# Neighbourhood attention phase: per-head-pair output staging, earlier value-tile loads and deferred output stores

A Trainium2 kernel in Tile, reviewed for correctness before it was run.

## The reference

~~~python
import jax, jax.numpy as jnp
from jax import lax
import numpy as np
D_MODEL = 1024
BATCH = 1
SEQ = 2048
DEPTH = 1
HEAD_DIM = 64
NA_HEADS = 8
NA_WIDTH = NA_HEADS * HEAD_DIM
GRID_W = 64
NA_ROWS_MAX = 8
NA_COLS = 16
SW_HEADS = 8
SW_KV_HEADS = 2
SW_GROUP = SW_HEADS // SW_KV_HEADS
SW_WIDTH = SW_HEADS * HEAD_DIM
SW_KV_WIDTH = SW_KV_HEADS * HEAD_DIM
SW_WINDOW = 128
SW_BLOCK = 128
MIX_WIDTH = NA_WIDTH + SW_WIDTH
IN_WIDTH = 3 * NA_WIDTH + SW_WIDTH + 2 * SW_KV_WIDTH
D_FF = 2816
CONV_W = 3
ROPE_THETA = 10000.0
EPS = 1e-6
NEG = -1e30
kernel_name = "hybrid_natten_swa_convffn_block"
def rmsnorm(x, g):
    xf = x.astype(jnp.float32)
    y = xf * lax.rsqrt(jnp.mean(xf * xf, axis=-1, keepdims=True) + EPS)
    return (y * g.astype(jnp.float32)).astype(x.dtype)
def rope(t, pos):
    half = HEAD_DIM // 2
    inv = ROPE_THETA ** (-jnp.arange(half, dtype=jnp.float32) / half)
    ang = pos.astype(jnp.float32)[:, None] * inv[None, :]
    cos = jnp.cos(ang)[None, :, None, :].astype(t.dtype)
    sin = jnp.sin(ang)[None, :, None, :].astype(t.dtype)
    t1, t2 = t[..., :half], t[..., half:]
    return jnp.concatenate([t1 * cos - t2 * sin, t2 * cos + t1 * sin], axis=-1)
def neighbourhood_attention(q, k, v, rpb):
    B, S = q.shape[0], q.shape[1]
    rows = S // GRID_W
    wr = min(NA_ROWS_MAX, rows)
    def grid(t):
        return t.reshape(B, rows, GRID_W, NA_HEADS, HEAD_DIM).transpose(0, 3, 1, 2, 4)
    r = jnp.arange(rows)
    rs = jnp.clip(r - wr // 2, 0, rows - wr)
    row_idx = rs[:, None] + jnp.arange(wr)[None, :]
    kb = jnp.take(grid(k), row_idx, axis=2).reshape(B, NA_HEADS, rows, wr * GRID_W, HEAD_DIM)
    vb = jnp.take(grid(v), row_idx, axis=2).reshape(B, NA_HEADS, rows, wr * GRID_W, HEAD_DIM)
    col = jnp.arange(GRID_W)
    cs = jnp.clip(col - NA_COLS // 2, 0, GRID_W - NA_COLS)
    col_ok = (col[None, :] >= cs[:, None]) & (col[None, :] < cs[:, None] + NA_COLS)
    dc = jnp.clip(col[None, :] - col[:, None] + NA_COLS - 1, 0, 2 * NA_COLS - 2)
    dr = row_idx - r[:, None] + NA_ROWS_MAX - 1
    bias = rpb[:, dr[:, None, :, None], dc[None, :, None, :]]
    bias = jnp.where(col_ok[None, None, :, None, :], bias.astype(jnp.float32), NEG)
    bias = bias.reshape(NA_HEADS, rows, GRID_W, wr * GRID_W)
    s = jnp.einsum('bhrqd,bhrkd->bhrqk', grid(q), kb,
                   preferred_element_type=jnp.float32) * (HEAD_DIM ** -0.5) + bias[None]
    p = jax.nn.softmax(s, axis=-1).astype(v.dtype)
    o = jnp.einsum('bhrqk,bhrkd->bhrqd', p, vb)
    return o.transpose(0, 2, 3, 1, 4).reshape(B, S, NA_WIDTH)
def window_sink_attention(q, k, v, sink):
    B, S = q.shape[0], q.shape[1]
    nb = S // SW_BLOCK
    qb = q.reshape(B, nb, SW_BLOCK, SW_KV_HEADS, SW_GROUP, HEAD_DIM)
    def band(t):
        tp = jnp.pad(t, ((0, 0), (SW_BLOCK, SW_BLOCK), (0, 0), (0, 0)))
        tp = tp.reshape(B, nb + 2, SW_BLOCK, SW_KV_HEADS, HEAD_DIM)
        return jnp.concatenate([tp[:, :-2], tp[:, 1:-1], tp[:, 2:]], axis=2)
    kw, vw = band(k), band(v)
    blk = jnp.arange(nb)[:, None] * SW_BLOCK
    qpos = blk + jnp.arange(SW_BLOCK)[None, :]
    kpos = blk - SW_BLOCK + jnp.arange(3 * SW_BLOCK)[None, :]
    ok = (jnp.abs(qpos[:, :, None] - kpos[:, None, :]) <= SW_WINDOW) \
        & ((kpos >= 0) & (kpos < S))[:, None, :]
    s = jnp.einsum('bnqhgd,bnkhd->bhgnqk', qb, kw,
                   preferred_element_type=jnp.float32) * (HEAD_DIM ** -0.5)
    s = jnp.where(ok[None, None, None], s, NEG)
    sk = sink.astype(jnp.float32).reshape(1, SW_KV_HEADS, SW_GROUP, 1, 1)
    m = jnp.maximum(jnp.max(s, axis=-1), sk)
    p = jnp.exp(s - m[..., None])
    den = jnp.sum(p, axis=-1) + jnp.exp(sk - m)
    p = (p / den[..., None]).astype(v.dtype)
    o = jnp.einsum('bhgnqk,bnkhd->bnqhgd', p, vw)
    return o.reshape(B, S, SW_WIDTH)
def setup_inputs(seed: int = 0) -> dict:
    key = jax.random.key(seed)
    ks = jax.random.split(key, 20)
    L, D = DEPTH, D_MODEL
    def nrm(k, shape, scale):
        return jax.random.normal(k, shape, jnp.float32) * scale
    return {
        "x": nrm(ks[0], (BATCH, SEQ, D), 1.0),
        "c": nrm(ks[1], (BATCH, D), 1.0),
        "w_ada": nrm(ks[2], (L, D, 6 * D), 0.5 * D ** -0.5),
        "b_ada": nrm(ks[3], (L, 6 * D), 0.02),
        "g_attn": 1.0 + nrm(ks[4], (L, D), 0.02),
        "w_in": nrm(ks[5], (L, D, IN_WIDTH), D ** -0.5),
        "na_rpb": nrm(ks[6], (L, NA_HEADS, 2 * NA_ROWS_MAX - 1, 2 * NA_COLS - 1), 0.1),
        "sw_sink": nrm(ks[7], (L, SW_HEADS), 0.5),
        "g_na_out": 1.0 + nrm(ks[8], (L, NA_WIDTH), 0.02),
        "g_sw_out": 1.0 + nrm(ks[9], (L, SW_WIDTH), 0.02),
        "w_out": nrm(ks[10], (L, MIX_WIDTH, D), MIX_WIDTH ** -0.5),
        "g_ffn": 1.0 + nrm(ks[11], (L, D), 0.02),
        "w_up": nrm(ks[12], (L, D, 2 * D_FF), D ** -0.5),
        "conv_w": nrm(ks[13], (L, CONV_W, D_FF), CONV_W ** -0.5),
        "conv_b": nrm(ks[14], (L, D_FF), 0.02),
        "w_down": nrm(ks[15], (L, D_FF, D), D_FF ** -0.5),
        "g_final": 1.0 + nrm(ks[16], (D,), 0.02),
    }
def reference(x, c, w_ada, b_ada, g_attn, w_in, na_rpb, sw_sink, g_na_out, g_sw_out,
              w_out, g_ffn, w_up, conv_w, conv_b, w_down, g_final):
    S = x.shape[1]
    pos = jnp.arange(S)
    splits = [NA_WIDTH, 2 * NA_WIDTH, 3 * NA_WIDTH, 3 * NA_WIDTH + SW_WIDTH,
              3 * NA_WIDTH + SW_WIDTH + SW_KV_WIDTH]
    for l in range(DEPTH):
        mod = jax.nn.silu(c) @ w_ada[l] + b_ada[l]
        shift_a, scale_a, gate_a, shift_f, scale_f, gate_f = [
            m[:, None, :] for m in jnp.split(mod, 6, axis=-1)]
        h = rmsnorm(x, g_attn[l]) * (1.0 + scale_a) + shift_a
        proj = h @ w_in[l]
        qa, ka, va, qb, kb, vb = jnp.split(proj, splits, axis=-1)
        Bn = x.shape[0]
        qa = qa.reshape(Bn, S, NA_HEADS, HEAD_DIM)
        ka = ka.reshape(Bn, S, NA_HEADS, HEAD_DIM)
        va = va.reshape(Bn, S, NA_HEADS, HEAD_DIM)
        qb = rope(qb.reshape(Bn, S, SW_HEADS, HEAD_DIM), pos)
        kb = rope(kb.reshape(Bn, S, SW_KV_HEADS, HEAD_DIM), pos)
        vb = vb.reshape(Bn, S, SW_KV_HEADS, HEAD_DIM)
        o_a = rmsnorm(neighbourhood_attention(qa, ka, va, na_rpb[l]), g_na_out[l])
        o_b = rmsnorm(window_sink_attention(qb, kb, vb, sw_sink[l]), g_sw_out[l])
        mix = jnp.concatenate([o_a, o_b], axis=-1) @ w_out[l]
        x = x + gate_a * mix
        h = rmsnorm(x, g_ffn[l]) * (1.0 + scale_f) + shift_f
        val, gt = jnp.split(h @ w_up[l], 2, axis=-1)
        gp = jnp.pad(gt, ((0, 0), (1, 1), (0, 0)))
        cw = conv_w[l]
        gc = gp[:, :-2] * cw[0] + gp[:, 1:-1] * cw[1] + gp[:, 2:] * cw[2] + conv_b[l]
        x = x + gate_f * ((jax.nn.silu(gc) * val) @ w_down[l])
    return rmsnorm(x, g_final)
_drawn_inputs = setup_inputs
def setup_inputs(seed=0):
    import zlib
    import numpy as np
    out = dict(_drawn_inputs(seed))
    spreads = {}
    factors = {'g_attn': 8.0,
     'na_rpb': 5.609,
     'sw_sink': 8.0,
     'g_na_out': 25.826,
     'g_sw_out': 24.909,
     'g_ffn': 8.0,
     'conv_b': 23.152,
     'g_final': 8.188}
    for name, (base, spread) in spreads.items():
        noise = np.random.default_rng([zlib.crc32(name.encode()), seed]).standard_normal(out[name].shape)
        drawn = base * np.exp(spread * noise) if base else spread * noise
        out[name] = __import__('jax').numpy.asarray(drawn.astype(out[name].dtype))
    for name, factor in factors.items():
        out[name] = (out[name] * factor).astype(out[name].dtype)
    return out
~~~

## The kernel before

This version passed the check below.

Parts that the change does not touch are left out, as marked.

~~~python
from contextlib import ExitStack
import concourse.bass as bass
import concourse.tile as tile
from concourse import mybir
from concourse._compat import with_exitstack
F32 = mybir.dt.float32
F32R = mybir.dt.float32r
I32 = mybir.dt.int32
AF = mybir.ActivationFunctionType
ALU = mybir.AluOpType
P = 128
S = 2048
D = 1024
KC = D // P
NT = S // P
NG = S // 512
HD = 64
NAH = 8
GW = 64
FF = 2816
NF = FF // P
EPS = 1e-6
BIG = 1e30
ROW0 = (0, 4, 12, 20)
ROWS = (12, 16, 16, 12)
CST = (0, 1, 3, 5)
SLOT = (0, 3, 7, 11)
COL0 = (0, 8, 24, 40)
COLS = (24, 32, 32, 24)
CSEG = (0, 1, 1, 2)
CW = (24, 32, 24)
NR = 23
COFF = (0, NR * 24, NR * 56)
TLEN = NR * 80
TROW = (0, 12, 12, 28)
RPB_PITCH = 47
# ... lines 37 to 62 left out
):
    nc = tc.nc
    PSUM = bass.MemoryType.PSUM
    DRAM = bass.MemoryType.DRAM
    V, A, G, T = nc.vector, nc.scalar, nc.gpsimd, nc.tensor
    cp = ctx.enter_context(tc.tile_pool(name="cp", bufs=1))
    dp = ctx.enter_context(tc.tile_pool(name="dp", bufs=1, space=DRAM))
    pad_right = ctx.enter_context(tc.tile_pool(name="pad_right", bufs=1, side="right"))
    pad_right.tile([P, 120], F32, tag="pad", name="pad_right")
# ... lines 72 to 76 left out
    def open_banks(ph, **counts):
        for use, n in counts.items():
            banks[use] = ph.enter_context(
                tc.tile_pool(name=nm("bank_" + use), bufs=n, space=PSUM, reuse_waits="tile")
            )
    def bank(use):
        return banks[use].tile([P, 512], F32, tag=use, name=nm(use))
# ... lines 84 to 87 left out
    def sb_pool(ph, name, bufs=1, side=None):
        return ph.enter_context(tc.tile_pool(name=name, bufs=bufs, side=side, reuse_waits="tile"))
# ... lines 90 to 104 left out
    ident = cp.tile([P, P], F32, tag="ident", name="ident")
    ones = cp.tile([P, P], F32, tag="ones", name="ones")
    rows_a = cp.tile([P, P], F32, tag="rows_a", name="rows_a")
    rows_b = cp.tile([P, P], F32, tag="rows_b", name="rows_b")
    def rows_of(ap):
        return ap.rearrange("o (r p) -> (o r) p", p=P)
    cols_a = cp.tile([P, 64], F32, tag="cols_a", name="cols_a")
    cols_b = cp.tile([P, 104], F32, tag="cols_b", name="cols_b")
    sc = cp.tile([P, KC], F32, tag="sc", name="sc")
    B_ADA, G_ATTN, G_FFN, G_MIX = 8, 56, 88, 96
    modc = cp.tile([P, 32], F32, tag="modc", name="modc")
    gate_a = cp.tile([P, D], F32, tag="gate_a", name="gate_a")
    gate_f_row = dp.tile([1, D], F32, tag="gate_f_row", name="gate_f_row")
    def rsqrt_steps(z, pool, ss, n, scale):
        v = [pool.tile([P, n], F32, tag=f"rs_v{i}", name=nm("rs_v")) for i in range(3)]
        V.tensor_scalar(v[0], ss, scale, EPS, op0=ALU.mult, op1=ALU.add)
        yield
        h = pool.tile([P, n], I32, tag="rs_h", name=nm("rs_h"))
# ... lines 123 to 127 left out
        t = pool.tile([P, n], F32, tag="rs_t", name=nm("rs_t"))
# ... lines 129 to 138 left out
    def rs_tile(pool, n):
        return pool.tile([P, n], F32, tag="rs_z", name=nm("rs_z"))
# ... lines 141 to 145 left out
    naq = dp.tile([512, 2, S], F32, tag="naq", name="naq")
    nak = dp.tile([512, S], F32, tag="nak", name="nak")
    nav = dp.tile([S, NAH * P], F32, tag="nav", name="nav")
    swq = dp.tile([NT, HD, 2, 2, 512], F32, tag="swq", name="swq")
    swk = dp.tile([HD, 2, 2, S], F32, tag="swk", name="swk")
    swv = dp.tile([S, 2 * P], F32, tag="swv", name="swv")
    b1u = dp.tile([P, TLEN], F32, tag="b1u", name="b1u")
    b1i = dp.tile([P, TLEN], F32, tag="b1i", name="b1i")
    nao = dp.tile([16, P, 512], F32, tag="nao", name="nao")
    x1d = [dp.tile([512, D], F32, tag=f"x1d{g}", name=f"x1d{g}") for g in range(NG)]
    x2d = dp.tile([S, 512], F32, tag="x2d", name="x2d")
    ffd = [
        [dp.tile([4, P, NF // 2, P], F32, tag=f"ffd{g}{i}", name=f"ffd{g}{i}") for i in range(2)] for g in range(NG)
# ... lines 159 to 168 left out
    def ln_tiles(xpool, nx, late=None):
        return [
            (late if late and t > 1 else xpool).tile(
                [P, D], F32, tag="big", name=nm("ln_x"), bufs=2 if late and t > 1 else nx
            )
            for t in range(4)
# ... lines 175 to 178 left out
    def ln_squares(pool, xt, ss=None, ts=range(4)):
        if ss is None:
            ss = pool.tile([P, 4], F32, tag="ln_ss", name=nm("ln_ss"))
        for t in ts:
            junk = pool.tile([P, D], mybir.dt.bfloat16, tag="ln_j", name=nm("ln_j"), bufs=1)
# ... lines 184 to 201 left out
    def ln_turn(pool, xt, hi, lo, a_col, s_col, nv=2, turned=None, act=0):
        turned = turned or {}
        for kc in range(KC):
            p = turned.pop(kc) if kc in turned else ln_tr(xt, kc)
            v = pool.tile([P, 512], F32, tag="ln_v", name=nm("ln_v"), bufs=nv)
# ... lines 207 to 211 left out
            A.copy(hi[:, kc, :], v)
            (V if kc % 2 and kc >= act else G).tensor_tensor(lo[:, kc, :], v, f(hi[:, kc, :]), op=ALU.subtract)
            yield
    def interleave(*parts):
# ... lines 216 to 222 left out
    with ExitStack() as ph:
# ... lines 224 to 227 left out
        hps = [hps[1], hps[2], hps[0]]
        ep = sb_pool(ph, "ep", 2)
        rope_t = ap.tile([P, NT, 96], F32, tag="rope", name="rope_t", bufs=1)
        def ada_tile(jb):
            return hps[2 if jb < 2 else 1].tile([P, KC, 512], F32, tag="hhi" if jb % 2 else "hlo", name=nm("ada_w"))
# ... lines 233 to 248 left out
        def acc_tile():
            return ep.tile([P, 512], F32, tag="ada_acc", name=nm("ada_acc"))
# ... lines 251 to 268 left out
        def ada_row(jb, dst=None):
# ... lines 270 to 272 left out
            bb = ep.tile([P, 512], F32, tag="ada_b", name=nm("ada_b"), bufs=1)
# ... lines 274 to 277 left out
        def turn_h(g, xt, **kw):
            hT[g] = tuple(hps[g % 3].tile([P, KC, 512], F32R, tag=t, name=nm(t)) for t in ("hhi", "hlo"))
            return ln_turn(ep, xt, *hT[g], 8, 0, **kw)
        def make_h(g, xt):
            interleave(turn_h(g, xt))
        def load_w_part(c0, n, kc, eng):
            raw = ap.tile([P, n], F32, tag="w_raw", name=nm("w_raw"), bufs=3)
            dma(raw, w_in2[kc * P : (kc + 1) * P, c0 : c0 + n])
            wh = wp.tile([P, n], F32R, tag="w_hi", name=nm("w_hi"))
            wl = wp.tile([P, n], F32R, tag="w_lo", name=nm("w_lo"))
# ... lines 288 to 300 left out
        def proj_T_steps(gs, ws, dst, scale, blocked=False):
            for g in gs:
# ... lines 303 to 305 left out
                for j in range(4):
# ... lines 307 to 309 left out
                    e = ap.tile([P, 2, 512], F32R, tag="ev", name=nm("ev"))
# ... lines 311 to 323 left out
        def proj_first(g, ws, dst, scale, evs=None):
            hi, lo = (t.rearrange("p k (i c j) -> p k c i j", c=4, j=16)[:, :, :, ::-1, :] for t in hT[g])
            ps = [mm_tile() for j in range(4)]
            for k in range(KC):
                for j in range(4):
                    wh, wl = (t[:, j * P : (j + 1) * P] for t in ws[k])
                    for i, (a, b) in enumerate(((wh, hi), (wh, lo), (wl, hi))):
                        T.matmul(ps[j], a, b[:, k], start=(k == 0 and i == 0), stop=(k == KC - 1 and i == 2))
                yield
            for j in range(4):
                if j:
                    yield
                e = evs[:, 2 * j : 2 * j + 2, :] if evs else ap.tile([P, 2, 512], F32R, tag="ev", name=nm("ev"))
                split_out(ps[j], e[:, 0, :], e[:, 1, :], scale)
                dma(dst[j * P : (j + 1) * P, :, g * 512 : (g + 1) * 512], e)
        def proj_v(gs, ws):
            for n in range(4 * gs[0], 4 * gs[-1] + 4):
                ps = proj_tile(n, ws, 512)
                e = ap.tile([P, NAH, 2, HD], F32R, tag="ev", name=nm("ev"))
                pv = ps.rearrange("p (h d) -> p h d", d=HD)
                split_out(pv, e[:, :, 0, :], e[:, :, 1, :], 1.0)
                dst = nav.rearrange("(r c y) e -> r y c e", c=GW, y=4)
                for y in range(2):
                    dma(dst[n // 2, 2 * (n % 2) + y], e[y * GW : (y + 1) * GW].rearrange("p h l d -> p (h l d)"))
        def rope(ps, n, nh):
            t = ps[:, : nh * HD].rearrange("p (h t e) -> p h t e", t=2, e=32)
            cos = rope_t[:, n, 0:32].unsqueeze(1).unsqueeze(1).broadcast_to([P, nh, 2, 32])
            ssn = rope_t[:, n, 32:96].rearrange("p (t e) -> p t e", t=2).unsqueeze(1).broadcast_to([P, nh, 2, 32])
            a = ap.tile([P, 512], F32, tag="ro_a", name=nm("ro_a"), bufs=1)
            b = ap.tile([P, 512], F32, tag="ro_b", name=nm("ro_b"), bufs=1)
            av = a[:, : nh * HD].rearrange("p (h t e) -> p h t e", t=2, e=32)
            bv = b[:, : nh * HD].rearrange("p (h t e) -> p h t e", t=2, e=32)
            V.tensor_tensor(av, t, cos, op=ALU.mult)
            V.tensor_tensor(bv, t[:, :, ::-1, :], ssn, op=ALU.mult)
            r = ap.tile([P, 512], F32, tag="ro_r", name=nm("ro_r"), bufs=3)
            G.tensor_tensor(r[:, : nh * HD], a[:, : nh * HD], b[:, : nh * HD], op=ALU.add)
            return r
        def swq_out(n, r):
# ... lines 362 to 364 left out
            e = ap.tile([P, 2, 512], F32R, tag="ev", name=nm("ev"))
            split_out(p, e[:, 0, :], e[:, 1, :], -0.125)
            for hh in range(2):
                dma(swq[n, :, :, hh, :], e[hh * HD : (hh + 1) * HD])
        def proj_swq(gs, ws):
            last = None
# ... lines 371 to 376 left out
        def swk_out(n, r, pk):
            T.transpose(pk[:, n % 4 * P : (n % 4 + 1) * P], r[:, :P], ident)
            if n % 4 == 3:
                g = n // 4
                e = ap.tile([P, 2, 512], F32R, tag="ev", name=nm("ev"))
                split_out(pk, e[:, 0, :], e[:, 1, :], 1.0)
                for i in range(2):
                    dma(swk[:, i, :, g * 512 : (g + 1) * 512], e[i * HD : (i + 1) * HD])
        def proj_swkv(gs, ws, swq_last):
            last = []
            for n in range(4 * gs[0], 4 * gs[-1] + 4):
                if n % 4 == 0:
                    pk = tr_tile()
                ps = proj_tile(n, ws, 256)
                last.append((n, rope(ps, n, 2), pk))
                e = ap.tile([P, 2, 2, HD], F32R, tag="ev2", name=nm("ev2"))
                split_out(ps[:, P : 2 * P].rearrange("p (h d) -> p h d", d=HD), e[:, :, 0, :], e[:, :, 1, :], 1.0)
                dma(swv[n * P : (n + 1) * P, :], e.rearrange("p h l d -> p (h l d)"))
                if swq_last:
# ... lines 396 to 401 left out
        def na_tables():
            raw = hps[1].tile([P, NR, 32], F32, tag="hhi", name="tb_raw")
# ... lines 404 to 406 left out
            for i, dd in enumerate((b1u, b1i)):
                m = hps[1].tile([P, TLEN], F32, tag="hlo", name=nm("tb_m"))
# ... lines 409 to 425 left out
        with tc.manual_schedule(engines={getattr(mybir.EngineType, e) for e in ("PE", "DVE", "Activation", "Pool", "SP")}):
            V.memset(ones, 1.0)
            A.activation(sc[:, 0:1], ones[:, 0:1], AF.Silu)
            xt = ln_tiles(ep, 4)
            ln_load(xt, x_rows(0), (0,))
            dma(ident, k_ident)
# ... lines 432 to 437 left out
            aw[0], aw[2] = ada_load(0), ada_load(2)
            ss = ln_squares(ep, xt, ts=(0, 1))
            p_ = tr_tile()
            T.transpose(p_[:, :64], rows_a[:64, :], ident[:64, :64])
            V.tensor_copy(cols_a, p_[:, :64])
            A.activation(sc, cols_a[:, 0:8], AF.Silu)
            ln_squares(ep, xt, ss, (2, 3))
            accs = [acc_tile(), acc_tile()]
            z = rs_tile(ep, 4)
            interleave(rsqrt_steps(z, ep, ss, 4, 1.0 / D), ada_steps(accs[0], aw[0]))
            ln_norm(ep, xt, ss, range(4), z)
            p_ = ada_turn(accs[:1])
            interleave(ada_steps(accs[1], aw[2]))
# ... lines 451 to 457 left out
            evs = hps[2].tile([P, KC, 512], F32R, tag="hhi", name="evs")
            first = proj_first(0, ws, naq, -0.125, evs)
            steps(turn, turn)
            ws.append(load_w_part(0, 512, 3, G))
            steps(turn, first, turn)
            aw[3] = ada_load(3)
            accs = [ada_acc(aw[i]) for i in (1, 3)]
            ws += [load_w_part(0, 512, k, G) for k in (4, 5)]
            x1 = hps[2].tile([P, KC, 512], F32, tag="hlo", name="ln_x1").rearrange("p (t a) b -> p t (a b)", t=4)
# ... lines 467 to 471 left out
            turned[5] = ln_tr(xt, 5)
            ws.append(load_w_part(0, 512, 6, G))
            ln_load(x1, x_rows(1), (2, 3))
            ss = ln_squares(ep, x1, ts=(0, 1))
            steps(first, turn, turn)
            ws.append(load_w_part(0, 512, 7, V))
            dma(rows_b[0:66], conv_w.rearrange("o k (r p) -> (o k r) p", p=P))
            dma(rows_b[66:88], rows_of(conv_b))
# ... lines 480 to 482 left out
            dma(rope_t, k_rope.rearrange("(n p) e -> p n e", p=P))
            ln_squares(ep, x1, ss, (2, 3))
            steps(turn)
            ln_norm(ep, x1, ss, (1, 3))
            steps(first, turn, first, first)
            turn = turn_h(1, x1)
            steps(turn, turn, first, turn)
            interleave(first)
            proj = proj_first(1, ws, naq, -0.125)
            x2 = ln_tiles(ep, 4)
            for _ in range(5):
                steps(turn, proj)
            ln_load(x2, x_rows(2))
            ss = ln_squares(ep, x2, ts=(0, 1))
            steps(proj)
            ln_squares(ep, x2, ss, (2, 3))
            interleave(turn, proj)
            p_ = tr_tile()
            T.transpose(p_[:, :104], rows_b[:104, :], ident[:104, :104])
            V.tensor_copy(cols_b, p_[:, :104])
        def norm_x(g):
            xt = ln_tiles(ep, 4)
            ln_load(xt, x_rows(g))
            ln_norm(ep, xt, ln_squares(ep, xt))
            return xt
        def pairs(it):
# ... lines 509 to 512 left out
        ws = load_w(512, 512)
        ln_norm(ep, x2, ss)
        interleave(proj_T_steps(gs, ws, nak, 1.0), turn_h(2, x2))
        proj_v(gs, load_w(1024, 512))
# ... lines 517 to 542 left out
    def sw_begin():
        sw["mask"] = mask = kp_.tile([P, 3 * P], F32, tag="mask", name="mask", bufs=1)
        dma(mask, k_swmask)
        sw["sk"] = sk = kp_.tile([P, 8], F32, tag="sk", name="sk", bufs=1)
        dma(sk, sw_sink.broadcast_to([P, 8]))
        sw["nsk"] = nsk = kp_.tile([P, 8], F32, tag="nsk", name="nsk", bufs=1)
        kp_.tile([P, 112], F32, tag="pad", name="pad_kp", bufs=1)
        sw["vsw"] = vsw = kp_.tile([P, NT, 2 * P], F32R, tag="vsw", name="vsw", bufs=1)
        for i in range(4):
            dma(vsw[:, 4 * i : 4 * i + 4, :], swv[i * 512 : (i + 1) * 512, :].rearrange("(n p) e -> p n e", p=P))
        kp_.tile([P, 80], F32, tag="pad2", name="pad_kp2", bufs=1)
    def sw_sinks():
        V.tensor_scalar(sw["nsk"], sw["sk"], -1.0, None, op0=ALU.mult)
    def sw_load(n):
        j0, j1 = max(n - 1, 0), min(n + 2, NT)
        nk = (j1 - j0) * P
        ta = kp_.tile([P, 2, 4, P], F32R, tag="ta", name=nm("ta"))
        dma(ta, swq[n].rearrange("d l h (j t) -> (d l) h j t", t=P))
        kw = kp_.tile([P, 2, 2, 3 * P], F32R, tag="kw", name=nm("kw"))
        for i in range(2):
            dma(kw[i::2, :, :, :nk], swk[:, :, :, j0 * P : j1 * P])
        return {
            "n": n, "j0": j0, "nj": j1 - j0, "ta": ta, "kw": kw,
            "sums": kp_.tile([P, 8], F32, tag="sums", name=nm("sums"), bufs=3),
            "nmx": kp_.tile([P, 8], F32, tag="nmx", name=nm("nmx"), bufs=3),
        }
    ss1 = cp.tile([P, NT], F32, tag="ss1", name="ss1")
    def load_wout(j):
        for kc in range(2 * (j % 4), 2 * (j % 4) + 2):
            cs = slice(j // 4 * 512, (j // 4 + 1) * 512)
            raw = lp.tile([P, 512], F32, tag="wo_raw", name=nm("wo_raw"), bufs=4)
            dma(raw, w_out2[kc * P : (kc + 1) * P, cs])
            gc = cols_b[:, G_MIX + kc : G_MIX + kc + 1]
            hi, lo = woh[:, kc, cs], wol[:, kc, cs]
            if kc % 2:
                G.tensor_scalar(raw, raw, gc, 1.0, op0=ALU.mult, op1=ALU.mult)
# ... lines 579 to 583 left out
    def sw_scores(u, hd):
# ... lines 585 to 592 left out
        st = sp_.tile([P, 512], F32, tag="st", name=nm("st"))
# ... lines 594 to 597 left out
        pe = sp_.tile([P, 512], F32, tag="pe", name=nm("pe"))
# ... lines 599 to 603 left out
    def sw_probs(u, hd):
# ... lines 605 to 609 left out
        if hd == 0:
            u["pt"] = [
                [pp_.tile([P, 14, P], F32R, tag=t, name=nm(t))[:, :12, :].rearrange("p (k e) q -> p k (e q)", e=4)
# ... lines 613 to 619 left out
    def sw_values(u, g):
        nj, j0 = u["nj"], u["j0"]
        po = bank("po")
        for k in range(nj):
            for i, pp in enumerate(u["pt"][g]):
                T.matmul(
                    po, sw["vsw"][:, j0 + k, g * P : (g + 1) * P], pp[:, k, :],
                    start=(k == 0 and i == 0), stop=(k == nj - 1 and i == 1),
                )
        u["ot"] = pp_.tile([P, 512], F32, tag="ot", name=nm("ot"))
        V.tensor_copy(u["ot"], po)
    def sw_out(u, g):
# ... lines 632 to 634 left out
        if g == 0:
            u["osw"] = lp.tile([P, 512], F32, tag="osw", name=nm("osw"))
        trv = tr.rearrange("p (b l d) -> p b l d", l=2, d=HD)
        t1 = pp_.tile([P, 4, HD], F32, tag="t1", name=nm("t1"))
        A.copy(t1, trv[:, :, 0, :])
        V.tensor_tensor(
            u["osw"][:, g * 256 : (g + 1) * 256].rearrange("p (b d) -> p b d", d=HD),
            trv[:, :, 1, :], t1, op=ALU.add,
        )
# ... lines 644 to 651 left out
    def row_squares(src, ss):
        junk = lq.tile([P, 512], mybir.dt.bfloat16, tag="junk", name=nm("junk"), bufs=1)
# ... lines 654 to 658 left out
    def na_mix(u):
        n = u["n"]
        nat = lp.tile([P, 512], F32, tag="nat", name=nm("nat"))
        for y in range(2):
            i = 7 - (2 * n + y) % 8
            b = n // 4
            dma(nat[y * GW : (y + 1) * GW, :], nao[4 * b : 4 * b + 4, 16 * i : 16 * i + 16, :])
        u["ss"] = wsp.tile([P, 2], F32, tag="ss", name=nm("ss"))
        row_squares(nat, u["ss"][:, 0:1])
        u["nat"] = nat
    def na_turned(u):
        u["mix"] = tuple(lq.tile([P, 8, P], F32R, tag=f"mix{i}", name=nm("mix")) for i in range(2))
        mix_part(u, 0, u["nat"])
    def sw_norm(u):
        osw = u["osw"]
        es = wsp.tile([P, 8], F32, tag="es", name=nm("es"))
# ... lines 675 to 678 left out
        on = lp.tile([P, 512], F32, tag="on", name=nm("on"))
        G.tensor_tensor(
            on.rearrange("p (h d) -> p h d", d=HD), osw.rearrange("p (h d) -> p h d", d=HD),
            es.unsqueeze(2).broadcast_to([P, 8, HD]), op=ALU.mult,
        )
        row_squares(on, u["ss"][:, 1:2])
        u["on"] = on
        unit_rows(u)
    def out_proj(u, q):
        n, hf = u["n"], q // 4
        cs = slice(hf * 512, (hf + 1) * 512)
        mh, ml = u["mix"]
        if q == 0:
            u["xt"] = lq.tile([P, D], F32, tag="xt", name=nm("xt"))
# ... lines 693 to 696 left out
        for k in (2 * (q % 4), 2 * (q % 4) + 1):
            for i, (a, b) in enumerate(((mh, woh), (mh, wol), (ml, woh))):
                T.matmul(ps, a[:, k, :], b[:, k, cs], start=(k == 0 and i == 0), stop=(k == 7 and i == 2))
        if q % 4 == 3:
            t = lq.tile([P, 512], F32, tag="gt", name=nm("gt"))
            V.tensor_tensor(t, ps, gate_a[:, cs], op=ALU.mult)
            (V if n == NT - 1 else G).tensor_tensor(xt[:, cs], xt[:, cs], t, op=ALU.add)
        if q == 7:
            dma(x1d[n // 4][n % 4 * P : (n % 4 + 1) * P, :], xt, A)
            junk = lq.tile([P, D], mybir.dt.bfloat16, tag="junk2", name=nm("junk"), bufs=1)
            A.activation(junk, xt, AF.Square, accum_out=ss1[:, n : n + 1])
    tl = []
    NC = 8
    WO_STEPS = (9, 11, 14, 16, 18, 20, 22, 24)
    def sw_step(i):
        if i < 8 * NT:
            if i % 8 == 0 and 0 < i < 8 * NT - 8:
                tl.append(sw_load(i // 8 + 1))
            sw_scores(tl[i // 8], i % 8)
        if i in WO_STEPS:
# ... lines 717 to 723 left out
        for g in range(2):
            for lag, fn in ((7, sw_values), (8, sw_out)):
                k = i - lag - 4 * g
                if k % 8 == 0 and 0 <= k // 8 < NT:
                    fn(tl[k // 8], g)
        for lag, fn in ((9, na_mix), (12, sw_norm), (16, na_turned)):
            k = i - lag
            if k % 8 == 0 and 0 <= k // 8 < NT:
                fn(tl[k // 8])
        k = i - 19
        if k % 8 == 0 and 0 <= k // 8 < NT:
            mix_part(tl[k // 8], 1, tl[k // 8]["on"])
    cph = ExitStack()
    open_banks(cph, mm=2, po=1, tr=3)
    with ExitStack() as ph:
        open_banks(ph, pn=1, bk=1)
        tp = sb_pool(ph, "tp")
        sp = sb_pool(ph, "sp", 2)
        qps = [None, sb_pool(ph, "qp1")]
        ep = sb_pool(ph, "ep_b", 3, side="right")
        qps[0] = sb_pool(ph, "qp0", side="right")
        onat = tp.tile([P, 16, 512], F32, tag="onat", name="onat")
        tabs = []
        for s in range(3):
            w = CW[s]
            tb = ep.tile([P, 40 * w], F32, tag=f"tab{s}", name=f"tab{s}", bufs=1)
            V.memset(tb[64:128, 8 * w : 12 * w], BIG)
            V.memset(tb[0:64, 28 * w : 32 * w], BIG)
            tabs.append(tb)
        def load_tab(h, s):
            tb, w = tabs[s], CW[s]
            def src(t, ni, row, n):
                return bass.AP(
# ... lines 757 to 768 left out
        def load_head(h):
            return tuple(qps[h % 2].tile([P, S], F32R, tag=t, name=nm(t)) for t in ("ta", "kh", "kl"))
        def load_part(h, j):
            hs = slice(h * HD, (h + 1) * HD)
            if j == 0:
                dma(qk[h][2], nak[hs, :].unsqueeze(1).broadcast_to([HD, 2, S]))
            else:
                dma(qk[h][0], naq[hs].rearrange("d l s -> (d l) s"))
        def split_keys(h, i, first=False):
            kh, kl = (t[:, i * 512 : (i + 1) * 512] for t in qk[h][1:])
            if first:
                A.copy(kh, f(kl))
            else:
                G.tensor_copy(kh, f(kl))
            (V if first else G).tensor_tensor(kl, f(kl), f(kh), op=ALU.subtract)
        def load_unit(h, cb, qk):
            w = COLS[cb]
            vt = ep.tile([P, 8, P], F32R, tag="vt", name=nm("vt"), bufs=3)
            src = nav[:, h * P : (h + 1) * P].rearrange("(r k) d -> k r d", k=4 * GW)
            dma(vt[: 4 * w], src[4 * COL0[cb] : 4 * (COL0[cb] + w)])
            return {
                "h": h, "cb": cb, "qk": qk, "vt": vt,
                "pth": pp_.tile([P, 14, P], F32R, tag="pth", name=nm("pth")),
                "ptl": pp_.tile([P, 14, P], F32R, tag="ptl", name=nm("ptl")),
                "sums": sp.tile([P, 4], F32, tag="sums", name=nm("sums"), bufs=6),
                "nmx": sp.tile([P, 4], F32, tag="nmx", name=nm("nmx"), bufs=4),
            }
        def na_scores(u, b):
            cb, (ta, kh, kl) = u["cb"], u["qk"]
            w = COLS[cb]
            ps = mm_tile()
            lq = ta[:, (4 * b + cb) * P : (4 * b + cb + 1) * P]
            for i, kk in enumerate((kh, kl)):
                T.matmul(
                    ps[:, : ROWS[b] * w], lq,
                    grid(kk)[:, ROW0[b] : ROW0[b] + ROWS[b], COL0[cb] : COL0[cb] + w],
                    start=(i == 0), stop=(i == 1),
                )
            u["ps", b] = ps
        def na_bias(u, b):
            cb = u["cb"]
            w = COLS[cb]
            n = ROWS[b] * w
            st = sp_.tile([P, 512], F32, tag="st", name=nm("st"))
            V.tensor_tensor_reduce(
                st[:, :n], u["ps", b][:, :n], tabs[CSEG[cb]][:, TROW[b] * w : TROW[b] * w + n],
                1.0, 3.0e38, ALU.add, ALU.min, u["nmx"][:, b : b + 1],
            )
            u["st", b] = st
        def na_exp(u, b):
            w = COLS[u["cb"]]
            n = ROWS[b] * w
            pe = sp_.tile([P, 512], F32, tag="pe", name=nm("pe"))
# ... lines 822 to 827 left out
        def na_turn(u, b):
            kp = 4 * COLS[u["cb"]]
            tr = tr_tile()
            for k in range(ROWS[b] // 4):
                T.transpose(tr[:kp, k * P : (k + 1) * P], u["pe", b][:, k * kp : (k + 1) * kp], ident)
            u["tr", b] = tr
        def na_part(u, b, low):
            kp = 4 * COLS[u["cb"]]
            nch = ROWS[b] // 4
            hi, lo = (u[t][:kp, SLOT[b] : SLOT[b] + nch, :] for t in ("pth", "ptl"))
# ... lines 838 to 842 left out
        def na_values(u, half):
            cb, vt = u["cb"], u["vt"]
            kp = 4 * COLS[cb]
            if half == 0:
                u["po"] = bank("pn" if cb % 2 else "po")
            po = u["po"]
            for r4 in (2 * half, 2 * half + 1):
                bs = [b for b in range(4) if CST[b] <= r4 < CST[b] + ROWS[b] // 4]
                sl = [SLOT[b] + r4 - CST[b] for b in bs]
                for pp in (u["pth"], u["ptl"]):
# ... lines 853 to 856 left out
                    T.matmul(
                        po[:, bs[0] * P : (bs[-1] + 1) * P], vt[:kp, r4, :], rhs,
                        start=(r4 == 0 and pp is u["pth"]), stop=(r4 == 7 and pp is u["ptl"]),
                        skip_group_check=True,
                    )
        def na_out(u, step):
            h, cb = u["h"], u["cb"]
            if step == 0:
                u["ot"] = pp_.tile([P, 512], F32, tag="ot", name=nm("ot"))
                if cb % 2:
                    A.copy(u["ot"], u["po"])
                else:
                    V.tensor_copy(u["ot"], u["po"])
            elif step == 1:
                u["bk"] = bank("bk")
                for b in range(4):
                    T.transpose(u["bk"][:, b * P : (b + 1) * P], u["ot"][:, b * P : (b + 1) * P], ident)
            elif step == 2:
                trv = u["bk"].rearrange("p (b l d) -> p b l d", l=2, d=HD)
                u["t1"] = pp_.tile([P, 4, HD], F32, tag="t1", name=nm("t1"))
                A.copy(u["t1"], trv[:, :, 0, :])
            else:
                trv = u["bk"].rearrange("p (b l d) -> p b l d", l=2, d=HD)
                t2 = sp.tile([P, 4, HD], F32, tag="t2", name=nm("t2"), bufs=2)
                V.tensor_tensor(t2, trv[:, :, 1, :], u["t1"], op=ALU.add)
                rs = sp.tile([P, 4], F32, tag="rs", name=nm("rs"))
                V.reciprocal(rs, u["sums"])
                G.tensor_tensor(
                    onat[:, cb : 16 : 4, h * HD : (h + 1) * HD], t2,
                    rs.unsqueeze(2).broadcast_to([P, 4, HD]), op=ALU.mult,
                )
        def na_store(u):
            h, cb = u["h"], u["cb"]
            if h == NAH - 1:
                n = slice(cb, 16, 4)
            elif h % 2 and cb == 3:
                n = slice(0, 16)
            else:
                return
            cs = slice((h - 1) * HD, (h + 1) * HD)
            dma(nao[n, :, cs].rearrange("n p e -> p n e"), onat[:, n, cs])
        nblk = 16 * NAH
        LOAD_STEPS = (1, 4)
        SPLIT_STEPS = (7, 8, 9, 10)
        units = []
        engines = {getattr(mybir.EngineType, e) for e in ("PE", "DVE", "Activation", "SP")}
        def at(k):
            return (units[k // 4], k % 4) if 0 <= k < nblk else None
        qk = {}
        def na_step(i):
            if i < nblk:
                h = i // 16
                if i == 0:
                    qk[0] = load_head(0)
                    for j in range(2):
                        load_part(0, j)
                    for j in range(4):
                        split_keys(0, j, first=True)
                    units.append(load_unit(0, 0, qk[0]))
                    load_tab(0, 0)
                    load_tab(0, 1)
                if i % 16 == 1:
                    load_tab(h, 2)
                if h + 1 < NAH:
                    if i % 16 == 1:
                        qk[h + 1] = load_head(h + 1)
                    if i % 16 in LOAD_STEPS:
                        load_part(h + 1, LOAD_STEPS.index(i % 16))
                    if i % 16 in SPLIT_STEPS:
                        split_keys(h + 1, SPLIT_STEPS.index(i % 16))
                if i % 4 == 3 and i + 1 < nblk:
                    units.append(load_unit((i + 1) // 16, (i + 1) // 4 % 4, qk[(i + 1) // 16]))
                if i % 16 == 5 and h + 1 < NAH:
                    load_tab(h + 1, 0)
                if i % 16 == 13 and h + 1 < NAH:
                    load_tab(h + 1, 1)
                if i == nblk - 11:
                    sw_begin()
                    tl.extend((sw_load(0), sw_load(1)))
                if i == nblk - 2:
                    sw_sinks()
                na_scores(*at(i))
# ... lines 939 to 943 left out
                na_bias(*at(i - 1))
            if at(i - 4):
                na_part(*at(i - 4), low=False)
            if at(i - 2):
                na_exp(*at(i - 2))
            if at(i - 5):
                na_part(*at(i - 5), low=True)
            for step in range(4):
                k = i - 11 - step
                if k >= 0 and k % 4 == 0 and k < nblk:
                    na_out(units[k // 4], step)
                    if step == 3:
                        na_store(units[k // 4])
        with tc.manual_schedule(engines=engines):
            for i in range(nblk):
                na_step(i)
        with tc.manual_schedule(engines={mybir.EngineType.PE}):
            for i in range(12):
                na_step(nblk + i)
                if i < NC:
                    sw_step(i)
    with ExitStack() as ph:
        open_banks(ph, op=2)
        wop = sb_pool(ph, "wop")
        lq = sb_pool(ph, "lq", 2)
        lp = sb_pool(ph, "lp", 2, side="right")
        wsp = sb_pool(ph, "sp2", 2, side="right")
        woh = wop.tile([P, 8, D], F32R, tag="woh", name="woh")
        wol = wop.tile([P, 8, D], F32R, tag="wol", name="wol")
# ... lines 973 to 977 left out
    with ExitStack() as ph:
# ... lines 979 to 985 left out
        lpr.tile([P, 32], F32, tag="pad", name="pad_lpr", bufs=1)
        h2 = []
        def turn(g, hp, xt, act=0):
            h2.append(
                tuple(hp.tile([P, KC, 512], F32R, tag=f"h2{i}{g}", name=f"h2{i}{g}") for i in "hl")
# ... lines 991 to 997 left out
        def load_up(c0, pool=None, eng=None):
            raw = (pool or lp).tile([P, KC, P], F32, tag="big", name=nm("up_raw"), bufs=6 if pool else 4)
            dma(raw, w_up2[:, c0 : c0 + P].rearrange("(k p) n -> p k n", p=P))
            wh = wp.tile([P, KC, P], F32R, tag="uw_h", name=nm("uw_h"))
            wl = wp.tile([P, KC, P], F32R, tag="uw_l", name=nm("uw_l"))
# ... lines 1003 to 1011 left out
        def up_gate(fc, pool=None, eng=None):
            return load_up(FF + fc * P, pool, eng), cvp.tile([P, S + 2], F32, tag="gt", name=nm("gt"))
# ... lines 1014 to 1020 left out
        def up_value(fc, gt):
            wv = load_up(fc * P)
            for g in range(NG):
                gc = cvp.tile([P, 512], F32, tag="gc", name=nm("gc"))
# ... lines 1025 to 1033 left out
                fo = cvp.tile([P, 512], F32, tag="fo", name=nm("fo"))
# ... lines 1035 to 1042 left out
        def gate_steps(w2, g):
            hi, lo = h2[g]
            for (wh, wl), gt in w2:
# ... lines 1046 to 1048 left out
                for k in range(KC):
                    for i, (a, b) in enumerate(((wh, hi), (wh, lo), (wl, hi))):
                        T.matmul(ps, a[:, k, :], b[:, k, :], start=(k == 0 and i == 0), stop=(k == KC - 1 and i == 2))
                    if k % 2:
                        yield
# ... lines 1054 to 1077 left out
    with ExitStack() as ph:
# ... lines 1079 to 1087 left out
        gate_f = cq.tile([P, D], F32, tag="gate_f", name="gate_f", bufs=1)
        gfin = cq.tile([P, D], F32, tag="gfin", name="gfin", bufs=1)
        ss2 = cq.tile([P, 2, NT], F32, tag="ss2", name="ss2", bufs=1)
        def load_ff(n, i):
            early = (2 * n + i) % 4 == 0
            fr, fh, fl = (
                pool.tile([P, 11, P], dt, tag=t, name=nm(t))
# ... lines 1095 to 1100 left out
        for hf in range(2):
            cs = slice(hf * 512, (hf + 1) * 512)
            ws = []
            for k in range(NF):
# ... lines 1105 to 1107 left out
                raw = rp.tile([P, 512], F32, tag="dn_raw", name=nm("dn_raw"))
                dma(raw, w_down2[k * P : (k + 1) * P, cs])
                i = (hf * NF + k) % 24
                wp = wpe if i < 8 else wpl
                wh = wp.tile([P, 512], F32R, tag="dw_h", name=nm("dw_h"))
                wl = wp.tile([P, 512], F32R, tag="dw_l", name=nm("dw_l"))
                A.copy(wh, raw)
                V.tensor_tensor(wl, raw, f(wh), op=ALU.subtract)
                ws.append((wh, wl))
            if hf == 0:
                dma(gate_f, gate_f_row.broadcast_to([P, D]))
            for n in range(NT):
                rw = slice(n * P, (n + 1) * P)
                ff = (load_ff(n, 0) if n else ff0) + load_ff(n, 1)
                x1 = lp.tile([P, 512], F32, tag="x1", name=nm("x1"))
                dma(x1, x1d[n // 4][n % 4 * P : (n % 4 + 1) * P, cs])
                ps = mm_tile()
                mm3(ps, 512, list(zip(ff, ws)))
                x2 = lp.tile([P, 512], F32, tag="x2", name=nm("x2"))
                V.tensor_tensor(x2, ps, gate_f[:, cs], op=ALU.mult)
                (V if n == NT - 1 else G).tensor_tensor(x2, x2, x1, op=ALU.add)
                A.activation(x1, x2, AF.Square, accum_out=ss2[:, hf, n : n + 1])
# ... lines 1130 to 1133 left out
                else:
                    xa = lp.tile([P, 512], F32, tag="xa", name=nm("xa"))
                    dma(xa, x2d[rw, :])
                    tot = lp.tile([P, 1], F32, tag="tot", name=nm("tot"))
# ... lines 1138 to 1140 left out
                    y = lp.tile([P, D], F32, tag="y", name=nm("y"), bufs=1)
# ... lines 1142 to 1144 left out
_INS = [
# ... lines 1146 to 1148 left out
_OUTS = [((1, S, D), "float32")]
def _shape_constants():
    import numpy as np
    ident = np.eye(P, dtype=np.float32)
    half = HD // 2
    inv = np.float32(10000.0) ** (-np.arange(half, dtype=np.float32) / np.float32(half))
    ang = np.arange(S, dtype=np.float32)[:, None] * inv[None, :]
    cos, sin = np.cos(ang), np.sin(ang)
    rope = np.concatenate([cos, -sin, sin], axis=1).astype(np.float32)
    mask = np.zeros((2, NAH, 16, TLEN), np.float32)
    for s in range(3):
        w = CW[s]
        seg = mask[..., COFF[s] : COFF[s] + NR * w].reshape(2, NAH, 16, NR, w)
        j = np.arange(16)[:, None]
        q = j + (0, 16, 48)[s]
        k = np.arange(w)[None, :] + (0, 8, 40)[s]
        cs = np.clip(q - 8, 0, GW - 16)
        bad = (k < cs) | (k >= cs + 16)
        dr = np.arange(NR) - 4
        seg[0] = np.where(bad[None, :, None, :], BIG, 0.0)
        seg[1] = np.where(bad[None, :, None, :] | ((dr < 3) | (dr > 10))[None, None, :, None], BIG, 0.0)
        mask[..., COFF[s] : COFF[s] + NR * w] = seg.reshape(2, NAH, 16, NR * w)
    d = np.arange(3 * P)[None, :] - P - np.arange(P)[:, None]
    swm = np.where(np.abs(d) <= 128, 0.0, BIG).astype(np.float32)
    return {"k_ident": ident, "k_rope": rope, "k_namask": mask.reshape(2, P, TLEN), "k_swmask": swm}
def kernel(**inputs):
# ... lines 1175 to 1186 left out
    for name, a in feed.items():
        arrays[f"in_{name}_dram"] = a
        args.append(nc.dram_tensor(f"in_{name}_dram", a.shape, _mybir.dt.from_np(a.dtype), kind="ExternalInput").ap())
    for i, (shape, dtype) in enumerate(_OUTS):
        dt = _mybir.dt.from_np(_np.dtype(dtype))
        args.append(nc.dram_tensor(f"out_{i}_dram", shape, dt, kind="ExternalOutput").ap())
# ... lines 1193 to 1197 left out
~~~

## The change

The full-width output staging tile of the neighbourhood-attention phase is replaced by one `[P, 16, 2 * HD]` tile per head pair, two in rotation, which frees 16 KiB per partition. Part of that room goes to five value buffers instead of three, and each value load from tile 2 on is issued one unit (four steps) earlier than before. Stores of the first three head pairs move to step `i - 20`, so that the in-order SP queue does not sit waiting on the GpSimd multiply. The last pair is still stored column block by column block, as soon as each is finished.

~~~diff
--- before.py
+++ after.py
@@ -741,9 +741,9 @@
         sp = sb_pool(ph, "sp", 2)
         qps = [None, sb_pool(ph, "qp1")]
         ep = sb_pool(ph, "ep_b", 3, side="right")
         qps[0] = sb_pool(ph, "qp0", side="right")
-        onat = tp.tile([P, 16, 512], F32, tag="onat", name="onat")
+        onat = {}
         tabs = []
         for s in range(3):
             w = CW[s]
             tb = ep.tile([P, 40 * w], F32, tag=f"tab{s}", name=f"tab{s}", bufs=1)
@@ -780,13 +780,17 @@
                 A.copy(kh, f(kl))
             else:
                 G.tensor_copy(kh, f(kl))
             (V if first else G).tensor_tensor(kl, f(kl), f(kh), op=ALU.subtract)
-        def load_unit(h, cb, qk):
+        def load_values(n):
+            h, cb = n // 4, n % 4
             w = COLS[cb]
-            vt = ep.tile([P, 8, P], F32R, tag="vt", name=nm("vt"), bufs=3)
+            vt = ep.tile([P, 8, P], F32R, tag="vt", name=nm("vt"), bufs=5)
             src = nav[:, h * P : (h + 1) * P].rearrange("(r k) d -> k r d", k=4 * GW)
             dma(vt[: 4 * w], src[4 * COL0[cb] : 4 * (COL0[cb] + w)])
+            vts.append(vt)
+        def load_unit(h, cb, qk):
+            vt = vts[4 * h + cb]
             return {
                 "h": h, "cb": cb, "qk": qk, "vt": vt,
                 "pth": pp_.tile([P, 14, P], F32R, tag="pth", name=nm("pth")),
                 "ptl": pp_.tile([P, 14, P], F32R, tag="ptl", name=nm("ptl")),
@@ -880,10 +884,12 @@
                 t2 = sp.tile([P, 4, HD], F32, tag="t2", name=nm("t2"), bufs=2)
                 V.tensor_tensor(t2, trv[:, :, 1, :], u["t1"], op=ALU.add)
                 rs = sp.tile([P, 4], F32, tag="rs", name=nm("rs"))
                 V.reciprocal(rs, u["sums"])
+                if h // 2 not in onat:
+                    onat[h // 2] = tp.tile([P, 16, 2 * HD], F32, tag="onat", name=nm("onat"), bufs=2)
                 G.tensor_tensor(
-                    onat[:, cb : 16 : 4, h * HD : (h + 1) * HD], t2,
+                    onat[h // 2][:, cb : 16 : 4, h % 2 * HD : (h % 2 + 1) * HD], t2,
                     rs.unsqueeze(2).broadcast_to([P, 4, HD]), op=ALU.mult,
                 )
         def na_store(u):
             h, cb = u["h"], u["cb"]
@@ -893,13 +899,13 @@
                 n = slice(0, 16)
             else:
                 return
             cs = slice((h - 1) * HD, (h + 1) * HD)
-            dma(nao[n, :, cs].rearrange("n p e -> p n e"), onat[:, n, cs])
+            dma(nao[n, :, cs].rearrange("n p e -> p n e"), onat[h // 2][:, n, :])
         nblk = 16 * NAH
         LOAD_STEPS = (1, 4)
         SPLIT_STEPS = (7, 8, 9, 10)
-        units = []
+        units, vts = [], []
         engines = {getattr(mybir.EngineType, e) for e in ("PE", "DVE", "Activation", "SP")}
         def at(k):
             return (units[k // 4], k % 4) if 0 <= k < nblk else None
         qk = {}
@@ -911,8 +917,9 @@
                     for j in range(2):
                         load_part(0, j)
                     for j in range(4):
                         split_keys(0, j, first=True)
+                    load_values(0)
                     units.append(load_unit(0, 0, qk[0]))
                     load_tab(0, 0)
                     load_tab(0, 1)
                 if i % 16 == 1:
@@ -923,8 +930,12 @@
                     if i % 16 in LOAD_STEPS:
                         load_part(h + 1, LOAD_STEPS.index(i % 16))
                     if i % 16 in SPLIT_STEPS:
                         split_keys(h + 1, SPLIT_STEPS.index(i % 16))
+                if i == 1:
+                    load_values(1)
+                if i % 4 == 3 and i + 5 < nblk:
+                    load_values(i // 4 + 2)
                 if i % 4 == 3 and i + 1 < nblk:
                     units.append(load_unit((i + 1) // 16, (i + 1) // 4 % 4, qk[(i + 1) // 16]))
                 if i % 16 == 5 and h + 1 < NAH:
                     load_tab(h + 1, 0)
@@ -951,10 +962,13 @@
             for step in range(4):
                 k = i - 11 - step
                 if k >= 0 and k % 4 == 0 and k < nblk:
                     na_out(units[k // 4], step)
-                    if step == 3:
+                    if step == 3 and units[k // 4]["h"] == NAH - 1:
                         na_store(units[k // 4])
+            k = i - 20
+            if k >= 0 and k % 4 == 0 and k < nblk - 16:
+                na_store(units[k // 4])
         with tc.manual_schedule(engines=engines):
             for i in range(nblk):
                 na_step(i)
         with tc.manual_schedule(engines={mybir.EngineType.PE}):
~~~

## The check

The check is the build for the chip, then a run in the instruction-level simulator with its race detector on. The run must end, and the outputs must be finite and agree with the reference within bounds. The ways it can end:

A. it passes
B. a data race: two accesses to the same memory (SBUF, PSUM or DRAM) that nothing orders, a PSUM bank conflict among them
C. a semaphore race: a wait that different increments can meet, or an increment or clear that is not ordered with a wait and can change what the wait sees
D. deadlock or hang: instructions wait on each other for ever, whether the build finds the cycle, the simulator stops, or the run times out
E. NaN or inf turns up in an output or on the way
F. wrong values: finite, but they differ from the reference by more than the check allows
G. a read of memory that was never written or still holds another tile's data, or an access out of bounds
H. the build refuses the kernel: no space, an operand or instruction that the hardware rules do not allow, or a check of the builder such as low-precision accumulation
I. the chip stops the program with an error

## The review, before the run

**Value-tile indexing.** `load_values(0)` runs at i = 0 and `load_values(1)` at i = 1. At i = 4m+3 the code calls `load_values(i // 4 + 2)`, which is m+2, under `i + 5 < nblk`. With nblk = 128 the last trip is i = 119, loading 31; i = 123 is excluded. That gives 0 to 31 in order, each once, so `vts[n]` is unit n. `load_unit` for unit m+1 at i = 4m+3 reads `vts[m+1]`, appended four steps earlier; unit 1 uses the load from i = 1. The `n // 4, n % 4` split matches `vts[4 * h + cb]`.

**Value slots.** Five slots: tile m+2, made at i = 4m+3, takes the slot of tile m-3. That unit starts at k = 4m-12, and its `po` is copied out at k+11 = 4m-1, so its matmuls precede the new load in code order. The old code reused the slot of unit m-2 at k+11, which was tighter. SP and PE are both in manual order and the wait points backwards, so no cycle forms. Partitions written (`vt[: 4 * w]`) still equal those read (`vt[:kp]`).

**Output tiles, two slots.** First writes are at step 3, i = k+14:
- Pair 0: first write i = 14, last write i = 42 (h=1, cb=3, k=28), store i = 48.
- Pair 1: first write i = 46, last write i = 74, store i = 80.
- Pair 2: first write i = 78, in pair 0's slot, whose store was issued at 48. Its own store is at i = 112 (k=92, below `nblk - 16` = 112).
- Pair 3: first write i = 110, in pair 1's slot, stored at 80.

Each slot's store therefore precedes its reuse in code, and Tile makes the first write wait for the release, which includes the DMA read. The multiply runs on GpSimd, which is outside the manual engine set. For its slot it waits on an older SP store, and its inputs `t2` and `rs` come from DVE instructions that stand before it, so `t2` with two buffers cannot close a loop through DVE.

**Stores, each exactly once.** The deferred call covers k < 112, so h is 0 to 6; only h = 1, 3, 5 with cb = 3 pass the conditions in `na_store`. For h = 7 the call stays at step 3, i = 126, 130, 134, 138; the last executed step is nblk+11 = 139. No pair is dropped or stored twice.

**Uninitialised reads.** A whole-pair store reads `onat[h // 2][:, n, :]` after all eight units (two heads, four column blocks) have written their 64 columns. For h = 7, the strided `slice(cb, 16, 4)` holds head 6's half from 16 steps earlier and head 7's half just written. No column is read unwritten.

**Shapes.** `h % 2 * HD` gives columns 0 to 63 or 64 to 127. The destination `[P, 4, 64]` matches `t2`. The DRAM side `nao[n, :, cs]` is 128 wide, like the new tile. Pairs write disjoint `nao` columns, and `na_mix` reads `nao` later as a tracked tile.

**Space.** The left side loses 16 KiB (32 down to 2 × 8) and the right side gains 8 KiB (two more 4 KiB `vt` slots). The phase total falls by 8 KiB per partition. Other tags in these pools are already created lazily, so creating `onat` inside `na_out` is nothing new.

**Reuse across phases.** `woh` now lies over both `onat` slots, `sp` and part of `qp1`, where before it lay over the single `onat`. These pools use `reuse_waits="tile"`, and the overlaid tiles' accessors all precede the new writers in code. The same kind of overlap existed before.

**Scoping.** `onat` is a dict changed by item assignment, and `vts` is bound before the first `na_step`. The reassigned `k` in `na_step` follows the loop that used it.

**Numerics and PSUM.** Operands, accumulation flags and banks are untouched.

The place that deserves least trust is the two-slot `onat` rotation together with the delayed store; the nearest reuse leaves 30 steps.

Chances: A 93%, B 1.5%, C 0.5%, D 2%, E 0.3%, F 0.7%, G 1%, H 0.8%, I 0.2%.

Forecast: A.

## The result

The version passed the check. It also gave the right result on a Trainium2 chip.

## Which parts matter

Each of these was run through the same check:

- the change without its part at lines 745 to 745 (from `onat = tp.tile([P, 16, 512], F32, tag="onat", name="onat")`) of the kernel before: was refused by the build ("AssertionError: In a pool, same tags must have the same bufs, align_bytes and offset, but bufs 2 != 1 or align_bytes 32 != 32 or offset None != None for onat /   line 1208, in kernel: tile_block(tc, *args) /   line 973, in tile_block: na_step(i)")

## Why

The pass rests on order in the code, which the printed lines let a reader count out, and on Tile adding the waits. The simulator ran with its race detector on and reported nothing.

**The two output slots.** Unit k/4 starts at step k and its multiply is at i = k+14. Pair p's units start at k = 32p to 32p+28, so its first write is at i = 32p+14 and its last at 32p+42. For pairs 0 to 2 the store is at `k = i - 20`, that is i = 32p+48. Pair p+2 takes the slot again at 32p+78, thirty steps after that store in code order. The store of pair p is the holder and stands first; the GpSimd multiply of pair p+2 is the waiter and stands later. The wait points backwards, so no cycle forms there. The wait has to be for the store's completion: the Trainium skill's page "DMA: Bandwidth & Descriptors" says the ordering available to a kernel author is the completion semaphore.

With one slot, pair 1's write at 46 would stand before pair 0's store at 48, a waiter ahead of its holder (not run). A lag under 14 would place the store before the multiply it should read (not run).

**Column indices.** The tile is 128 wide, and the write uses `h % 2 * HD`. Keeping `h * HD` would put head 2 at columns 128 to 191, outside the tile (not run).

**Stores.** `k < nblk - 16` covers heads 0 to 6. Of these, `na_store` acts only where h is odd and cb = 3, which is three stores. Head 7 keeps its four stores at step 3, the last at i = 138, before the final step, 139. Without the deferred call, `nao` columns 0 to 383 would never be written (not run).

**Value tiles.** `load_values` runs for 0, 1, and then m+2 at i = 4m+3. The guard `i + 5 < nblk` stops after tile 31 at i = 119. A guard of `i + 1 < nblk` would also ask for tile 32 at i = 123, head 8, past the 1024 columns of `nav` (not run).

With five slots, tile m+2 replaces tile m-3, whose `po` is copied at i = 4m-1, four steps before the load. With the old three, it would replace tile m-1, whose `po` is copied only at 4m+7; `na_part` with `low=True` for its block 3 stands at 4m+4, so the load at 4m+3 would wait on value matmuls that stand later in the code (not run).

**What the partial run decides.** Restoring only the old `onat` line was refused: "same tags must have the same bufs", "bufs 2 != 1 ... for onat". The old one-buffer tile and the new two-buffer tile cannot share the tag in pool `tp`, so removing the old allocation is required for the build. That run never reached the simulator and says nothing about the rotation, the lag or the value loads.

**Not settled.** No run isolates `bufs=5`, the lag of 20 or the guards. Lines 939 to 943, part of `na_step`, are left out; the end of the value matmuls is inferred from the copy of `po`. Whether the change is faster is not shown.

## On a chip

A simulator pass alone leaves open whether the real timing of DMAs and engines keeps the same order; here the version also gave the right result on a Trainium2 chip, as the result states. No timing was shown, so nothing says whether the earlier loads and later stores gain any speed.

## The review in hindsight

The review was right, and the deciding step was putting step numbers on each `onat` slot: pair 0 stored at 48 and its slot written again at 78, pair 1 stored at 80 and written again at 110. That showed each wait pointing backwards in code. The same method closed the value tiles, where tile m+2 was matched with tile m-3 and the copy of `po` at 4m-1.

It also counted the ends of both loops, where such a rewrite easily goes wrong: tile 31 loaded at i = 119, and the last store at 138 against a last step of 139.

One point it did not raise is the one the partial run exposed. Two allocations of one tag in a pool must agree in `bufs`, so the new `onat` call builds only because the old one is gone. The finished version has a single `tp.tile` call site for that tag, so the omission does not affect the forecast.

## What to carry to other kernels

When a large staging tile is cut into a rotation of smaller ones, number the steps of each slot's first write, last write and last read, and check that the last read stands in code before the slot's next first write. When a load is moved earlier, recount which older tile it replaces and when that tile's last reader runs. Remove every old allocation of the tag, since the build refuses a pool in which one tag appears with two values of `bufs`.
